# A change to a kernel

A Trainium2 kernel in Tile. Each change is traced through the code before it is run; then its result is given, and at the end why.

## The inputs

From the reference program:

~~~python
D_MODEL = 1024
BATCH = 1
SEQ = 1024
DEPTH = 1
N_MEM = 256
D_MIX = D_MODEL
ML_HEADS = 4
ML_DH = D_MIX // 2 // ML_HEADS
ML_W = ML_HEADS * ML_DH
ML_CHUNK = 64
CONV_W = 4
FX_HEADS = 8
FX_DH = (D_MIX - ML_W) // FX_HEADS
FX_W = FX_HEADS * FX_DH
Q_BLOCK = 128
X_HEADS = 4
X_DH = D_MODEL // X_HEADS
D_FF = 4 * D_MODEL
EPS = 1e-6
IN_SIZES = (2 * ML_W, ML_W, ML_W, ML_HEADS, ML_HEADS, FX_W, FX_W, FX_W, FX_HEADS)
IN_COLS = 4 * ML_W + 2 * ML_HEADS + 3 * FX_W + FX_HEADS
kernel_name = "hymba_mlstm_fox_hybrid"
_drawn_inputs = setup_inputs
def setup_inputs(seed: int = 0) -> dict:
    key = jax.random.key(seed)
    ks = jax.random.split(key, 24)
    f32 = jnp.float32
    def w(k, shape, fan_in):
        return jax.random.normal(k, shape, f32) * (fan_in ** -0.5)
    def gain(k, shape):
        return 1.0 + 0.1 * jax.random.normal(k, shape, f32)
    def small(k, shape):
        return 0.01 * jax.random.normal(k, shape, f32)
    return {
        "x": jax.random.normal(ks[0], (BATCH, SEQ, D_MODEL), f32),
        "mem": jax.random.normal(ks[1], (BATCH, N_MEM, D_MODEL), f32),
        "ln1": gain(ks[2], (DEPTH, D_MODEL)),
        "w_in": w(ks[3], (DEPTH, D_MODEL, IN_COLS), D_MODEL),
        "ml_conv_w": w(ks[4], (DEPTH, CONV_W, 2 * ML_W), CONV_W),
        "ml_conv_b": small(ks[5], (DEPTH, 2 * ML_W)),
        "ml_b_i": small(ks[6], (DEPTH, ML_HEADS)),
        "ml_b_f": 3.0 + 0.1 * jax.random.normal(ks[7], (DEPTH, ML_HEADS), f32),
        "ml_norm": gain(ks[8], (DEPTH, ML_W)),
        "fx_b_f": 3.0 + 0.1 * jax.random.normal(ks[9], (DEPTH, FX_HEADS), f32),
        "w_out": w(ks[10], (DEPTH, D_MIX, D_MODEL), D_MIX),
        "ln_x": gain(ks[11], (DEPTH, D_MODEL)),
        "ln_mem": gain(ks[12], (DEPTH, D_MODEL)),
        "w_xq": w(ks[13], (DEPTH, D_MODEL, D_MODEL), D_MODEL),
        "w_xkv": w(ks[14], (DEPTH, D_MODEL, 2 * D_MODEL), D_MODEL),
        "w_xo": w(ks[15], (DEPTH, D_MODEL, D_MODEL), D_MODEL),
        "ln2": gain(ks[16], (DEPTH, D_MODEL)),
        "w_ff1": w(ks[17], (DEPTH, D_MODEL, D_FF), D_MODEL),
        "w_ff2": w(ks[18], (DEPTH, D_FF, D_MODEL), D_FF),
        "ln_f": gain(ks[19], (D_MODEL,)),
    }
def setup_inputs(seed=0):
    import zlib
    import numpy as np
    out = dict(_drawn_inputs(seed))
    spreads = {}
    factors = {'ml_conv_b': 8.0,
     'ml_b_i': 64.0,
     'ml_b_f': 30.192,
     'fx_b_f': 31.696,
     'ln_x': 5.23,
     'ln_mem': 3.704}
    for name, (base, spread) in spreads.items():
        noise = np.random.default_rng([zlib.crc32(name.encode()), seed]).standard_normal(out[name].shape)
        drawn = base * np.exp(spread * noise) if base else spread * noise
        out[name] = __import__('jax').numpy.asarray(drawn.astype(out[name].dtype))
    for name, factor in factors.items():
        out[name] = (out[name] * factor).astype(out[name].dtype)
    return out
~~~

## The kernel

This version passes the check below. Parts that the changes do not touch are left out, as marked.

~~~python
from contextlib import ExitStack
import numpy as np
import concourse.bass as bass
import concourse.tile as tile
from concourse import mybir
from concourse._compat import with_exitstack
F32 = mybir.dt.float32
F32R = mybir.dt.float32r
AF = mybir.ActivationFunctionType
ALU = mybir.AluOpType
PSUM = bass.MemoryType.PSUM
DRAM = bass.MemoryType.DRAM
P = 128
T = 1024
TH = 512
D = 1024
KT = D // P
NM = 256
MLH = 4
FXH = 8
FXD = 64
XH = 4
# ... lines 23 to 34 left out
def hybrid_layer(ctx: ExitStack, tc: tile.TileContext, a: dict, out: bass.AP):
    nc = tc.nc
    v, s, g = nc.vector, nc.scalar, nc.gpsimd
    pool = ctx.enter_context(tc.tile_pool(name="sb", bufs=1))
    psum = ctx.enter_context(tc.tile_pool(name="ps", bufs=1, space=PSUM))
    dram = ctx.enter_context(tc.tile_pool(name="dr", bufs=1, space=DRAM))
# ... lines 41 to 44 left out
    def sb(tag, shape, bufs, dt=F32):
        return pool.tile(shape, dt, tag=tag, name=name(tag), bufs=bufs)
    def act(dt=F32R):
        return sb("act", [P, 8, TH], 7, dt)
    def quarters(dt=F32):
        t = act(dt).rearrange("p (i a) b -> p i (a b)", i=4)
        return [t[:, i] for i in range(4)]
    BUFS = dict(a=1, b=2, c=2, d=2, e=2, f=2, p=2, y=1)
    def w4(shape=(P, 1024), dt=F32):
        t = sb("w4", [P, 1024], 5, dt)[: shape[0]]
        return t.rearrange("p (a b) -> p a b", b=shape[2]) if len(shape) == 3 else t
    def z4():
        return sb("z4", [P, T + 3], 2)
    def w2(tag, n=512, dt=F32, p=P):
# ... lines 59 to 79 stand in the diff
    ones = const("ones", [P, 1])
    g.memset(ones, 1.0)
    ident = const("ident", [P, P])
    g.memset(ident, 1.0)
    g.affine_select(out=ident, in_=ident, pattern=[[-1, P]], compare_op=ALU.is_equal, fill=0.0, base=0, channel_multiplier=1)
# ... lines 85 to 90 left out
    half = const("half", [P, 8])
    g.memset(half, -0.5)
    vec = const("vec", [P, a["vec"].shape[1]])
    def split(hi, lo, src, scale=None):
        if scale is None:
            s.activation(hi, src, AF.Copy)
            return v.tensor_tensor(out=lo, in0=src, in1=hi.bitcast(F32), op=ALU.subtract)
        else:
            s.activation(hi, src, AF.Copy, scale=scale)
            return v.scalar_tensor_tensor(out=lo, in0=src, scalar=scale, in1=hi.bitcast(F32), op0=ALU.mult, op1=ALU.subtract)
    aid = [v]
    spare = {}
    def rotate(*tags):
        spare[tags] = spare.get(tags, -1) + 1
        return w2(tags[spare[tags] % len(tags)])
    def weights(src, n=1024):
        return weight_parts(weight_load(src, n))
    def weight_load(src, n=1024):
        raw = sb("wr", [P, 1024], 2)[:, :n]
        load(raw, src)
        return raw
    def weight_parts(raw):
        n = raw.shape[1]
        hi = sb("wh", [P, 1024], 3, F32R)[:, :n]
        lo = sb("wl", [P, 1024], 3, F32R)[:, :n]
        parts = 2 if aid[0] is g else 1
# ... lines 117 to 119 left out
        for i in range(parts):
            c = slice(i * n // parts, (i + 1) * n // parts)
            (v if i else aid[0]).tensor_tensor(out=lo[:, c], in0=raw[:, c], in1=hi[:, c].bitcast(F32), op=ALU.subtract)
        return hi, lo
    def mm3(ps, w, x, first, last, more=False):
        nc.tensor.matmul(ps, w[1], x[0], start=first, stop=False, skip_group_check=more)
        nc.tensor.matmul(ps, w[0], x[1], start=False, stop=False, skip_group_check=more)
        nc.tensor.matmul(ps, w[0], x[0], start=False, stop=last, skip_group_check=more)
# ... lines 128 to 137 stand in the diff
        v.tensor_scalar(out=t, in0=t, scalar1=-0.5, scalar2=1.5, op0=ALU.mult, op1=ALU.add)
        v.tensor_tensor(out=out_, in0=y, in1=t, op=ALU.mult)
    def spread(ps, cols, n):
        for t in range(n):
            nc.tensor.matmul(ps[:, t * P : (t + 1) * P], cols[:, t : t + 1].broadcast_to([P, P]), ident, start=True, stop=True)
# ... lines 143 to 145 left out
    def square_sum(acc, x, first, by=s, add=v):
        sq = acc if first else w2("c")[:, : x.shape[-1]]
        if by is s:
            s.activation(sq, x, AF.Square)
        else:
            by.tensor_tensor(out=sq, in0=x, in1=x, op=ALU.mult)
        if not first:
            add.tensor_tensor(out=acc, in0=sq, in1=acc, op=ALU.add)
    def rsqrt_row(acc, r, nt, parts=1, bank=None):
        bank = bank or ov_
        ps = bank()
        for t in range(nt):
            for e in range(parts):
                at = (e * nt + t) * P
                nc.tensor.matmul(ps[:, t : t + 1], acc[:, at : at + P], ones, start=e == 0, stop=e == parts - 1)
        rsqrt_cols(r, ps[:, :nt], 1.0 / D, nt)
        rb = bank()
        spread(rb, r, nt)
        return rb[:, : nt * P]
    row = const("row", [P, T])
    rcol = const("rcol", [P, 8])
    def proj(w, x, tiles, kn=KT, order=None, into=None):
        wv = both(w, lambda t: t.rearrange("p (k c) -> p k c", k=kn))
        for half, n in order or [(hf, n) for n in range(tiles) for hf in range(2)]:
            ps = mm() if into is None else into
            for k in range(kn):
                mm3(ps, both(wv, lambda t: t[:, k, n * P : (n + 1) * P]), both(x[half], lambda t: t[:, k]), k == 0, k == kn - 1)
            yield n, half, ps
    VEC = {}
    at = 0
    for n_, w_ in (("ln1", 8), ("ln_x", 8), ("ln_mem", 8), ("ln2", 8), ("ln_f", 8), ("conv_w", 32), ("conv_b", 8), ("ml_norm", 4), ("b_i", 1), ("b_f", 1)):
        VEC[n_] = at
        at += w_
# ... lines 179 to 202 stand in the diff
            mm3(ps[:, :NM], both(w, lambda t: t[:, k]), (hm[:, 0, k], hm[:, 1, k]), k == 0, k == KT - 1)
        lo = w2("p", NM)
        with tc.high_priority():
            v.tensor_tensor(out=lo, in0=ps[:, :NM], in1=row_m, op=ALU.mult)
        hi = w2("p", NM, F32R)
# ... lines 208 to 214 stand in the diff
            for k in range(KT):
                x = (hm[:, 0, k, t * P : (t + 1) * P], hm[:, 1, k, t * P : (t + 1) * P])
                mm3(ps, x, both(ws[k // 4], lambda z: z[:, k % 4]), k == 0, k == KT - 1)
            o = w2("p", dt=F32R).rearrange("p (e c) -> p e c", e=2)
            with tc.high_priority():
                split(o[:, 0], o[:, 1], ps, rcol_m[:, t : t + 1])
            load(vxd[hd, :, :, t], o.bitcast(F32))
    xa = act(F32)
# ... lines 223 to 288 stand in the diff
    for src, dst in ((slice(0, 4), 0), (slice(4, 16), 64)):
        n_ = src.stop - src.start
        split(wg[:, :, dst : dst + n_], wg[:, :, dst + 32 : dst + 32 + n_], wg_raw[:, :, src])
    lf, ii, e, q = (t[:GW] for t in quarters())
    for hf in range(2):
        ps = mm()
        for k in range(KT):
            for p_ in (1, 0):
                nc.tensor.matmul(ps, wg[:, k], h[hf][p_][:, k], start=k == 0 and p_ == 1, stop=k == KT - 1 and p_ == 0)
        sl = slice(hf * TH, hf * TH + TH)
        for dst, q0, b in ((ii, 0, "b_i"), (lf, 64, "b_f")):
# ... lines 300 to 306 stand in the diff
    poly = log1p_poly()
    v.tensor_scalar(out=q, in0=e, scalar1=poly[0], scalar2=poly[1], op0=ALU.mult, op1=ALU.add)
    v.tensor_tensor(out=q, in0=q, in1=e, op=ALU.mult)
    for c in poly[2:]:
        v.scalar_tensor_tensor(out=q, in0=q, scalar=c, in1=e, op0=ALU.add, op1=ALU.mult)
# ... lines 312 to 328 left out
    for dst, src in ((gcol, rel), (emc, top)):
        tps = ov_()
        for j in range(8):
            nc.tensor.transpose(tps[:, j * MLH : (j + 1) * MLH], src[0:MLH, j * P : (j + 1) * P], ident[:MLH, :MLH])
        s.activation(dst.rearrange("p a b -> p (a b)"), tps[:, : 8 * MLH], AF.Copy if dst is gcol else AF.Exp, scale=1.0 if dst is gcol else -1.0)
    decay = dram.tile([2, 2, GW, T], F32, name="decay")
    cut = (w4(dt=F32R)[:GW], w4(dt=F32R)[:GW])
    for sign in range(2):
# ... lines 337 to 411 stand in the diff
            cols = col("m", 8, 1)
            m0, self.m1, self.n, wc = (cols[:, i:j] for i, j in ((0, 1), (1, 2), (2, 3), (4, 8)))
            load(m0, rows[hd : hd + 1, TH - 1 : TH].broadcast_to([P, 1]))
            s.activation(wc, gcol[:, 0:4, hd], AF.Exp, bias=m0)
            v.tensor_scalar(out=wc, in0=wc, scalar1=float(P) ** -0.5, scalar2=None, op0=ALU.mult)
# ... lines 417 to 423 stand in the diff
            v.tensor_tensor(
                out=kw.rearrange("p (j c) -> p j c", j=4),
                in0=kt.rearrange("p (j c) -> p j c", j=4),
                in1=wc.rearrange("p (j o) -> p j o", o=1).broadcast_to([P, 4, P]),
                op=ALU.mult,
# ... lines 429 to 435 stand in the diff
            for j in range(4):
                nc.tensor.matmul(ps[:, 256:257], kw[:, j * P : (j + 1) * P], ones, start=j == 0, stop=j == 3, skip_group_check=True)
            c32 = w2("c", P)
            s.activation(c32, ps[:, P : 2 * P], AF.Copy)
            v.tensor_tensor(out=c32, in0=ps[:, 0:P], in1=c32, op=ALU.add)
            c2 = w2("y", 2 * P, F32R)
            self.c = c2[:, 0:P], c2[:, P:]
            v.tensor_copy(self.n, ps[:, 256:257])
            split(*self.c, c32)
        def carry(self):
            hd, q = self.hd, self.q
# ... lines 447 to 453 stand in the diff
            g.tensor_tensor(out=den, in0=q[0][:, TH:].bitcast(F32), in1=q[1][:, TH:].bitcast(F32), op=ALU.add)
            v.scalar_tensor_tensor(out=den, in0=den, scalar=self.n, in1=e, op0=ALU.mult, op1=ALU.mult)
            self.num1, self.den1 = num, den
        def half(self, hf):
# ... lines 458 to 470 stand in the diff
                s.activation(wt[:, c0:], nmb[:, c0:], AF.Exp, bias=gcol[:, j, hd : hd + 1])
                n_ = d0 * P + P - c0
                g.affine_select(out=wt[:, c0 : c0 + n_], in_=wt[:, c0 : c0 + n_], pattern=[[1, n_]], compare_op=ALU.is_ge, fill=0.0, base=c0 - d0 * P, channel_multiplier=-1)
                v.scalar_tensor_tensor(out=wt[:, c0:], in0=sp[:, c0:], scalar=float(P) ** -0.5, in1=wt[:, c0:], op0=ALU.mult, op1=ALU.mult)
                wh, wl = w2("d", dt=F32R), w2("e", dt=F32R)
# ... lines 476 to 482 left out
            if hf:
                nsb = self.num1
                v.tensor_tensor(out=nsb, in0=num, in1=nsb, op=ALU.add)
                s.activation(sq, nsb, AF.Square)
            else:
# ... lines 488 to 512 stand in the diff
                v.scalar_tensor_tensor(out=y, in0=og[:, hf * TH : hf * TH + TH], scalar=1.0, in1=y, op0=ALU.add, op1=ALU.mult)
                yh, yl = w2("y", dt=F32R), y.bitcast(F32R)
# ... lines 515 to 551 stand in the diff
                nc.tensor.matmul(sp[:, : c2 - c0], qs[:, it], kh[:, c0:c2], start=False, stop=c1 < wid)
                if c1 == wid:
# ... lines 554 to 591 stand in the diff
        for p_ in range(2):
            load(t[:, p_, : k1 - k0].bitcast(F32), mix[hf, p_, :, k0:k1])
        return [(t[:, 0, k], t[:, 1, k]) for k in range(k1 - k0)]
    def mix_tile(k, hf):
        t = w2("b", dt=F32R), w2("c", dt=F32R)
        for p_ in range(2):
            load(t[p_].bitcast(F32), mix[hf, p_, :, k])
        return t
    def out_proj(w_src, src, hf, sink):
        kn = len(src)
        per = w_src.shape[2] // (kn * P)
        for n in range(KT):
            if n % per == 0:
                w = both(weights(w_src[n // per], kn * per * P), lambda t: t.rearrange("p (k c) -> p k c", k=kn))
            at_ = n % per * P
# ... lines 607 to 609 left out
            sink(n, hf, ps)
            yield
    def half_sink(n, hf, ps):
        t = rotate("p", "a")
        load(t, a["x"][:, n, hf * TH : hf * TH + TH])
# ... lines 615 to 699 stand in the diff
        hi, lo = act(), act()
        acc = w2("b")
        def full_sink(n, hf, ps):
            t = rotate("p", "d", "e")
            load(t, x1d[hf, :, n])
            v.tensor_tensor(out=t, in0=ps, in1=t, op=ALU.add)
            done = load(x1d[hf, :, n], t)
# ... lines 707 to 713 left out
    def cross_head(hd, hf, oh, ol):
# ... lines 715 to 727 left out
        pts = [(w2("d", dt=F32R), w2("e", dt=F32R)) for _ in range(2)]
# ... lines 729 to 731 left out
        for i in range(4):
            sp = sps[i // 2]
# ... lines 734 to 747 left out
        for kk in range(2):
            n = 2 * hd + kk
            ov = ov_()
            for m in range(2):
                mm3(ov, both(vx_parts, lambda z: z[:, m, kk * P : (kk + 1) * P]), pts[m], m == 0, m == 1)
            split(oh[:, n], ol[:, n], ov)
    os_ = []
    for hf in range(2):
        oh, ol = act(), act()
        for hd in range(XH):
# ... lines 758 to 764 stand in the diff
        y = ys[hf]
        acc = w2("b")
        for n in range(KT):
            for _, _, ps in proj(weights(a["w_xo"][n]), os_, 1, order=[(hf, 0)]):
                t = rotate("p", "y", "a")
                load(t, x1d[hf, :, n])
                v.tensor_tensor(out=y[n], in0=ps, in1=t, op=ALU.add)
                square_sum(acc, y[n], n == 0)
            load(x2d[:, n // 2, n % 2, hf], y[n])
        if hf == 0:
            rbs.append(rsqrt_row(acc, col("r", 4), 4))
    NB = 8
# ... lines 777 to 786 stand in the diff
        t = act()
        return t[:, 0:4], t[:, 4:8]
    H = {c: h_tile() for c in ("11", "21")}
    def raw_pair(p_, n0, n1):
        raws = [sb("wr", [P, 1024], 2) if p_ % 2 else z4()[:, :1024] for _ in range(2)]
        for raw, n in zip(raws, (n0, n1)):
# ... lines 793 to 797 left out
    def left_up(p_, group):
# ... lines 799 to 802 left out
        hi, lo = (sb(t, [P, 1024], 3, F32R) for t in ("wh", "wl"))
# ... lines 804 to 816 left out
    raws = {}
# ... lines 818 to 821 left out
    for p_ in range(2, NP - 2):
# ... lines 823 to 826 left out
    for at, (p_, i) in enumerate(jobs):
# ... lines 828 to 834 left out
    def cut_h(c, hf, ks=range(4)):
# ... lines 836 to 848 left out
    parts = [[ys[hf][4 * i + k] for k in range(4)] for i in range(2) for hf in range(2)]
# ... lines 850 to 870 left out
    class Pair:
# ... lines 872 to 874 left out
        def add(self, out_, ps, x):
            v.tensor_tensor(out=out_, in0=ps, in1=x, op=ALU.add)
        def run(self, i, l):
            r = H[RIGHTS[i]]
            at_ = {1: "a", 2: "a", 5: "c", 3: "c", 6: "b", 7: "b", 4: "b"}[i]
# ... lines 880 to 909 left out
    def put(dst, x):
        hi = rotate("d", "e").bitcast(F32R)
# ... lines 912 to 917 left out
        to = lambda c: [right[b][ORDER.index(c), :, p_, k] for p_ in range(2)]
# ... lines 919 to 939 left out
    for at, (p_, i) in enumerate(jobs):
# ... lines 941 to 951 left out
    after = [None]
    def left(src):
        q = sb("wr", [P, 1024], 2)
        after[0] = load(q, src)
        q = q.rearrange("p (q c) -> p q c", q=4)
        q21, q11, q12, q22 = (q[:, i] for i in range(4))
        sums = z4()[:, :1024].rearrange("p (q c) -> p q c", q=4)
# ... lines 959 to 963 left out
        hs, ls = (sb(t, [P, 1024], 3, F32R).rearrange("p (q c) -> p q c", q=4) for t in ("wh", "wl"))
# ... lines 965 to 979 left out
    steps = [(b, m) for b in range(NB - 1) for m in range(4)]
# ... lines 981 to 989 left out
        for i, hf in ((0, 1), (1, 0)):
            g.tensor_tensor(out=x[:, i, hf], in0=x[:, i, hf], in1=x[:, 1, 1], op=op)
    for at, (b, m) in enumerate(steps):
# ... lines 993 to 1026 left out
    def finish(acc, hf, c0, wid, parts):
        rb = rsqrt_row(acc, col("r", wid // P), wid // P, parts, bank)
        at_ = slice(hf * TH + c0, hf * TH + c0 + wid)
# ... lines 1030 to 1035 left out
    for hf, c0, c1, order in ((0, 0, TH, range(KT)), (1, 0, 256, range(KT)), (1, 256, TH, (6, 7, 4, 5, 2, 3, 0, 1))):
        wid = c1 - c0
        parts = 1 if wid == TH else 2
        acc = w2("b")
# ... lines 1040 to 1059 left out
def _layout(i):
# ... lines 1061 to 1063 left out
    w_in = f("w_in")[0]
# ... lines 1065 to 1068 left out
    quarters = lambda w: np.ascontiguousarray(w.reshape(2, 2, 128, -1, 2, 128)[[0, 0, 1, 1], :, :, :, [1, 0, 0, 1]].transpose(3, 2, 0, 1, 4)).reshape(-1, 128, 1024)
    pad = lambda x: np.pad(x, (0, 128 - x.size))[:, None]
    vec = np.concatenate(
        [vc(f(n).reshape(-1)) for n in ("ln1", "ln_x", "ln_mem", "ln2", "ln_f")]
        + [f("ml_conv_w")[0].reshape(4, 8, 128).transpose(2, 1, 0).reshape(128, 32)]
        + [vc(f("ml_conv_b")[0]), vc(f("ml_norm")[0]), pad(f("ml_b_i")[0]), pad(np.concatenate([f("ml_b_f")[0], f("fx_b_f")[0]]))],
        axis=1,
    )
# ... lines 1077 to 1107 left out
~~~

## The check

Each version is built for the chip and then run in the instruction-level simulator with its race detector on. The run must end, and the outputs must be finite and agree with the reference within bounds. A version can fail by a data race, a semaphore race, a deadlock, NaN or inf, wrong values, a read of memory that it has not written, or a refusal by the build. The simulator fills memory that was never written with NaN and refuses most reads of bytes that still belong to an earlier tile. Tile gives a tile its slot at its first write; tiles of one tag take their slots in the order in which the code first writes them, while other ready work may be reordered; a deadlock over slots is found when the kernel is built.

## Change 1, to the kernel above

~~~diff
--- before.py
+++ after.py
@@ -59,21 +59,22 @@
         return sb("r_" + tag, [P, 512], BUFS[tag], dt)[:p, :n]
     def col(tag, n=1, bufs=3):
         return sb("c_" + tag, [P, 8], bufs)[:, :n]
-    PBUFS = dict(sc=3, mm=1, m2=1, tp=2, ov=1)
+    PBUFS = dict(mm=2, sc=1, fs=2, tp=1, fo=1, ov=1)
     def ps_tile(tag):
         return psum.tile([P, 512], F32, tag=tag, name=name(tag), bufs=PBUFS[tag])
+    banks = dict(mm=["mm"], sc=["sc"], tp=["tp"])
+    turn = {}
+    def in_turn(use):
+        turn[use] = turn.get(use, -1) + 1
+        return ps_tile(banks[use][turn[use] % len(banks[use])])
     def sc():
-        return ps_tile("sc")
+        return in_turn("sc")
     def tp():
-        return ps_tile("tp")
+        return in_turn("tp")
     def ov_():
         return ps_tile("ov")
-    turn = [0]
-    banks = ["mm", "tp", "m2", "tp"]
     def mm():
-        tag = banks[turn[0] % len(banks)]
-        turn[0] += 1
-        return ps_tile(tag)
+        return in_turn("mm")
     def const(n, shape, dt=F32):
         return pool.tile(shape, dt, tag=n, name=n, bufs=1)
     load = nc.sync.dma_start
@@ -128,10 +129,14 @@
     def both(pair, f):
         return f(pair[0]), f(pair[1])
     def rsqrt_cols(out_, sums, scale, n):
+        for _ in rsqrt_steps(out_, sums, scale, n):
+            pass
+    def rsqrt_steps(out_, sums, scale, n):
         var = col("var", n)
         v.tensor_scalar(out=var, in0=sums, scalar1=scale, scalar2=EPS, op0=ALU.mult, op1=ALU.add)
         y = col("y", n)
         g.tensor_tensor(out=y, in0=var, in1=half[:, :n], op=ALU.pow)
+        yield
         t = col("t", n)
         v.tensor_tensor(out=t, in0=y, in1=y, op=ALU.mult)
         v.tensor_tensor(out=t, in0=t, in1=var, op=ALU.mult)
@@ -179,24 +184,23 @@
     load(vec, a["vec"])
     kxd = dram.tile([XH, P, 2, 2, NM], F32, name="kxd")
     vxd = dram.tile([XH, P, 2, 2, NM], F32, name="vxd")
-    hmd = dram.tile([P, 2, KT, NM], F32, name="hmd")
     row_m = const("row_m", [P, NM])
     rcol_m = const("rcol_m", [P, 2])
+    hm = act().rearrange("p a b -> p (a b)").rearrange("p (e k c) -> p e k c", e=2, k=KT)
     def mem_prepare():
         acc = w2("b")
+        raws = []
         for i in range(KT // 2):
-            raw = w2("f")
-            load(raw.rearrange("p (k c) -> p k c", k=2), a["mem"][:, 2 * i : 2 * i + 2])
-            square_sum(acc, raw, i == 0)
-            hi = w2("p", dt=F32R)
+            raws.append(w2("fe"[i % 2]))
+            load(raws[i].rearrange("p (k c) -> p k c", k=2), a["mem"][:, 2 * i : 2 * i + 2])
+        for i, raw in enumerate(raws):
             for e in range(2):
                 c = slice(e * NM, e * NM + NM)
-                gain = vec[:, VEC["ln_mem"] + 2 * i + e :][:, 0:1]
-                split(hi[:, c], raw[:, c].bitcast(F32R), raw[:, c], gain)
-            for p_, t in enumerate((hi.bitcast(F32), raw)):
-                load(hmd[:, p_, 2 * i : 2 * i + 2], t.rearrange("p (k c) -> p k c", k=2))
-        s.activation(row_m, rsqrt_row(acc, rcol_m, 2, 2), AF.Copy)
-    def mem_keys(hm, n):
+                k = 2 * i + e
+                split(hm[:, 0, k], hm[:, 1, k], raw[:, c], vec[:, VEC["ln_mem"] + k :][:, 0:1])
+            square_sum(acc, raw, i == 0)
+        return acc
+    def mem_keys(n):
         w = both(weights(a["w_xk"][n]), lambda t: t.rearrange("p (k c) -> p k c", k=KT))
         ps = mm()
         for k in range(KT):
@@ -208,7 +212,7 @@
         split(hi, lo.bitcast(F32R), lo)
         load(kxd[n // 2, :, 0, n % 2], hi.bitcast(F32))
         load(kxd[n // 2, :, 1, n % 2], lo)
-    def mem_values(hm, hd):
+    def mem_values(hd):
         ws = [both(weights(a["w_xv"][hd, i]), lambda t: t.rearrange("p (k c) -> p k c", k=4)) for i in range(2)]
         for t in range(2):
             ps = mm()[:, :NM]
@@ -223,66 +227,52 @@
     xb = act(F32)
     xs = [[t[:, k] for k in range(KT)] for t in (xa, xb)]
     h = [(act(), act()), (act(), act())]
-    mlqk = dram.tile([MLH, P, 4, T], F32, name="mlqk")
-    ogd = dram.tile([MLH, P, T], F32, name="ogd")
+    accs = [w2("d"), w2("d")]
+    def load_x(hf, k):
+        load(xs[hf][k], a["x"][:, k, hf * TH : hf * TH + TH])
+    def norm_x(hf):
+        rb = rsqrt_row(accs[hf], col("r", 4), 4)
+        sl = slice(hf * TH, hf * TH + TH)
+        s.activation(row[:, sl], rb, AF.Copy)
+        for k in range(KT):
+            v.scalar_tensor_tensor(out=xs[hf][k], in0=xs[hf][k], scalar=vec[:, VEC["ln1"] + k :][:, 0:1], in1=row[:, sl], op0=ALU.mult, op1=ALU.mult)
+            split(h[hf][0][:, k], h[hf][1][:, k], xs[hf][k])
+    s.activation(row_m, rsqrt_row(mem_prepare(), rcol_m, 2, 2), AF.Copy)
+    for n in range(8):
+        mem_keys(n)
+        for k in (2 * n, 2 * n + 1):
+            load_x(*divmod(k, KT))
+            square_sum(accs[k // KT], xs[k // KT][k % KT], k % KT == 0, add=g)
+        if n == 4:
+            norm_x(0)
+    wg_raw = z4()[:, : KT * 16].rearrange("p (k c) -> p k c", k=KT)
+    load(wg_raw, a["w_gate"])
+    for n in range(XH):
+        mem_values(n)
+        if n == 0:
+            norm_x(1)
     mvd = dram.tile([MLH, P, 8, 2 * P], F32, name="mvd")
     fvd = dram.tile([FXH, P, 8, 2 * FXD], F32, name="fvd")
     fqk = dram.tile([2, 2, 4, P, T], F32, name="fqk")
     def values_sink(dst, n, dim):
         def sink(t, c, ps):
-            o = rotate("b", "a", "d", "e", "f").bitcast(F32R).rearrange("p (h e c) -> p h e c", h=n, e=2)
-            split(o[:, :, 0], o[:, :, 1], ps.rearrange("p (h c) -> p h c", h=n), rcol[:, t : t + 1])
+            o = rotate("b", "d", "e", "f").bitcast(F32R).rearrange("p (h e c) -> p h e c", h=n, e=2)
+            split(o[:, :, 0], o[:, :, 1], ps.rearrange("p (h c) -> p h c", h=n))
             load(dst[n * c : n * c + n, :, t].rearrange("h p c -> p h c"), o.bitcast(F32).rearrange("p h e c -> p h (e c)"))
         return sink
     mv_sink = values_sink(mvd, 2, P)
     fv_sink = values_sink(fvd, 4, FXD)
-    def load_x(hf, i):
-        for k in range(4 * i, 4 * i + 4):
-            load(xs[hf][k], a["x"][:, k, hf * TH : hf * TH + TH])
-    def load_x(hf, k):
-        load(xs[hf][k], a["x"][:, k, hf * TH : hf * TH + TH])
-    raws = [sb("wr", [P, 1024], 2) for _ in range(2)]
-    for k in range(KT):
-        if k % 2 == 0:
-            c = slice(k % 4 * 256, k % 4 * 256 + 512)
-            load(raws[k // 4][:, c], a["w_mv"][0, k // 4, :, c])
-        load_x(0, k)
-    for k in range(KT):
-        load_x(1, k)
-    wg_raw = z4()[:, : KT * 16].rearrange("p (k c) -> p k c", k=KT)
-    load(wg_raw, a["w_gate"])
-    ws = [(sb("wh", [P, 1024], 3, F32R), sb("wl", [P, 1024], 3, F32R)) for _ in range(2)]
-    tiles = [[ps_tile(t)[:, 0:256] for t in ts] for ts in (("mm", "tp", "m2", "tp"), ("sc", "sc", "sc", "mm"))]
-    accs = [w2("b") for _ in range(2)]
-    def cut_x(hf, k):
-        split(h[hf][0][:, k], h[hf][1][:, k], xs[hf][k], vec[:, VEC["ln1"] + k :][:, 0:1])
-    def first_values(hf, k, t):
-        w = both(ws[k // 4], lambda z: z[:, k % 4 * 256 : k % 4 * 256 + 256])
-        mm3(tiles[hf][t], both(h[hf], lambda z: z[:, k, t * P : (t + 1) * P]), w, k == 0, k == KT - 1)
-    def factors(hf):
-        s.activation(row[:, hf * TH : hf * TH + TH], rsqrt_row(accs[hf], rcol[:, 4 * hf : 4 * hf + 4], 4), AF.Copy)
-    for k in range(KT):
-        c = slice(k % 4 * 256, k % 4 * 256 + 256)
-        s.activation(ws[k // 4][0][:, c], raws[k // 4][:, c], AF.Copy)
-        (g if k % 2 == 0 and k else v).tensor_tensor(out=ws[k // 4][1][:, c], in0=raws[k // 4][:, c], in1=ws[k // 4][0][:, c].bitcast(F32), op=ALU.subtract)
-        cut_x(0, k)
-        square_sum(accs[0], xs[0][k], k == 0, g if k % 2 else s)
-        for t in range(4):
-            first_values(0, k, t)
-    factors(0)
-    for k in range(KT):
-        cut_x(1, k)
-    for t in range(4):
-        mv_sink(t, 0, tiles[0][t])
-    for ts in ((0, 1, 2), (3,)):
-        for k in range(KT):
-            for t in ts:
-                first_values(1, k, t)
-    for k in range(KT):
-        square_sum(accs[1], xs[1][k], k == 0)
-    factors(1)
-    for t in range(4, 8):
-        mv_sink(t, 0, tiles[1][t - 4])
+    def token_major(w_src, sink, c):
+        ws = [both(weights(w_src[c, i]), lambda t: t.rearrange("p (k c) -> p k c", k=4)) for i in range(2)]
+        for t in range(8):
+            hf, tt = divmod(t, 4)
+            ps = mm()[:, 0:256]
+            for k in range(KT):
+                x = both(h[hf], lambda z: z[:, k, tt * P : (tt + 1) * P])
+                mm3(ps, x, both(ws[k // 4], lambda z: z[:, k % 4]), k == 0, k == KT - 1)
+            sink(t, c, ps)
+            if t % 2:
+                yield
     GW = 12
     wg = w4((P, KT, P), F32R)
     g.memset(wg.bitcast(F32), 0.0)
@@ -300,7 +290,6 @@
             t = w2("c", p=GW)
             s.activation(t, ps[q0 + 32 : q0 + 32 + GW], AF.Copy)
             v.tensor_tensor(out=t, in0=ps[q0 : q0 + GW], in1=t, op=ALU.add)
-            v.tensor_tensor(out=t, in0=t, in1=row[:GW, sl], op=ALU.mult)
             v.tensor_scalar(out=dst[:, sl], in0=t, scalar1=vec[0:GW, VEC[b] : VEC[b] + 1], scalar2=None, op0=ALU.add)
     s.activation(e, lf, AF.Abs)
     s.activation(e, e, AF.Exp, scale=-1.0)
@@ -337,75 +326,67 @@
         split(cut[0], cut[1], cum, 1.0 - 2.0 * sign)
         for p_ in range(2):
             load(decay[sign, p_], cut[p_].bitcast(F32))
-    def token_major(w_src, sink, cs=(0, 1)):
-        for c in cs:
-            ws = [both(weights(w_src[c, i]), lambda t: t.rearrange("p (k c) -> p k c", k=4)) for i in range(2)]
-            for t in range(8):
-                hf, tt = divmod(t, 4)
-                ps = mm()[:, 0:256]
-                for k in range(KT):
-                    x = both(h[hf], lambda z: z[:, k, tt * P : (tt + 1) * P])
-                    mm3(ps, x, both(ws[k // 4], lambda z: z[:, k % 4]), k == 0, k == KT - 1)
-                sink(t, c, ps)
+    def some(steps, n):
+        for _ in range(n):
+            if next(steps, 0) == 0:
+                return
+    def merged(*threads):
+        done = [0] * len(threads)
+        while any(done[i] < n for i, (_, n) in enumerate(threads)):
+            i = min((i for i in range(len(threads)) if done[i] < threads[i][1]), key=lambda i: (done[i] + 0.5) / threads[i][1])
+            done[i] += 1
+            if next(threads[i][0], 0) == 0:
+                done[i] = threads[i][1]
+            else:
+                yield
     def conv_silu(n, dst):
         w = weights(a["w_in"][n])
         z = z4()
         g.memset(z[:, 0:3], 0.0)
         for _, hf, ps in proj(w, h, 1):
-            v.tensor_tensor(out=z[:, 3 + hf * TH : 3 + hf * TH + TH], in0=ps, in1=row[:, hf * TH : hf * TH + TH], op=ALU.mult)
+            s.activation(z[:, 3 + hf * TH : 3 + hf * TH + TH], ps, AF.Copy)
+            if hf == 0:
+                yield
         y = z4()[:, :T]
         cw = VEC["conv_w"] + 4 * n
-        v.tensor_scalar(out=y, in0=z[:, 0:T], scalar1=vec[:, cw : cw + 1], scalar2=vec[:, VEC["conv_b"] + n : VEC["conv_b"] + n + 1], op0=ALU.mult, op1=ALU.add)
+        s.activation(y, z[:, 0:T], AF.Identity, scale=vec[:, cw : cw + 1], bias=vec[:, VEC["conv_b"] + n : VEC["conv_b"] + n + 1])
         for j in range(1, 4):
             v.scalar_tensor_tensor(out=y, in0=z[:, j : j + T], scalar=vec[:, cw + j : cw + j + 1], in1=y, op0=ALU.mult, op1=ALU.add)
         t = z[:, 0:T]
         s.activation(t, y, AF.Tanh, scale=0.5)
         v.scalar_tensor_tensor(out=y, in0=t, scalar=1.0, in1=y, op0=ALU.add, op1=ALU.mult)
-        hi, lo = w4(dt=F32R), w4(dt=F32R)
-        split(hi, lo, y, 0.5)
-        load(dst[:, 0], hi.bitcast(F32))
-        load(dst[:, 1], lo.bitcast(F32))
+        split(*dst(), y, 0.5)
+        yield
     def fx_project(which, n):
         w = weights(a["w_in"][12 + 4 * which + n])
         for _, hf, ps in proj(w, h, 1):
-            lo = w2("p")
-            v.scalar_tensor_tensor(out=lo, in0=ps, scalar=1.0 if which else FXD ** -0.5, in1=row[:, hf * TH : hf * TH + TH], op0=ALU.mult, op1=ALU.mult)
-            hi = w2("p", dt=F32R)
-            split(hi, lo.bitcast(F32R), lo)
+            hi, lo = w2("p", dt=F32R), w2("p", dt=F32R)
+            split(hi, lo, ps, None if which else FXD ** -0.5)
             load(fqk[which, 0, n, :, hf * TH : hf * TH + TH], hi.bitcast(F32))
-            load(fqk[which, 1, n, :, hf * TH : hf * TH + TH], lo)
-    def ml_gate(hd):
-        og = w4()
-        for _, hf, ps in proj(weights(a["w_in"][8 + hd]), h, 1):
-            o = og[:, hf * TH : hf * TH + TH]
-            v.tensor_tensor(out=o, in0=ps, in1=row[:, hf * TH : hf * TH + TH], op=ALU.mult)
-            s.activation(o, o, AF.Tanh, scale=0.5)
-        load(ogd[hd], og)
-    token_major(a["w_mv"], mv_sink, (1,))
-    token_major(a["w_fv"], fv_sink)
-    mem_prepare()
-    for hd in range(MLH):
-        conv_silu(hd, mlqk[hd, :, 0:2])
-        fx_project(0, hd)
-        fx_project(1, hd)
-        conv_silu(MLH + hd, mlqk[hd, :, 2:4])
-        ml_gate(hd)
+            load(fqk[which, 1, n, :, hf * TH : hf * TH + TH], lo.bitcast(F32))
+            yield
     mix = dram.tile([2, 2, P, KT, TH], F32, name="mix")
     class Head:
         def __init__(self, hd):
             self.hd = hd
+            self.qk = []
+        def room(self, i):
+            if not self.qk:
+                self.qk += quarters(F32R)
+                self.q, self.k = self.qk[:2], self.qk[2:]
+            return (self.q, self.k)[i]
+        def gate(self):
+            self.og = w4()
+            for _, hf, ps in proj(weights(a["w_in"][8 + self.hd]), h, 1):
+                s.activation(self.og[:, hf * TH : hf * TH + TH], ps, AF.Tanh, scale=0.5)
+                yield
         def load(self):
             hd = self.hd
-            t = act()
-            for i in range(4):
-                load(t[:, 2 * i : 2 * i + 2].rearrange("p a b -> p (a b)").bitcast(F32), mlqk[hd, :, i])
-            qk = [t[:, 2 * i : 2 * i + 2].rearrange("p a b -> p (a b)") for i in range(4)]
-            self.q, self.k = qk[:2], qk[2:]
-            mv = [sb(t, [P, 1024], 3, F32R) for t in ("wh", "wl")]
+            mv = [w4(dt=F32R) for _ in range(2)]
             for i in range(2):
                 load(mv[i].bitcast(F32), mvd[hd, :, 4 * i : 4 * i + 4].rearrange("p t c -> p (t c)"))
             self.mv = [mv[j // 4][:, j % 4 * 256 : j % 4 * 256 + 256] for j in range(8)]
-            self.dens, self.sqs = col("dens", 8), col("sqs", 8)
+            self.dens, self.sqs = col("dens", 8, 2), col("sqs", 8, 2)
             self.nums = []
         def state(self):
             hd, k = self.hd, self.k
@@ -417,7 +398,8 @@
             v.tensor_scalar(out=self.m1, in0=m0, scalar1=-1.0, scalar2=None, op0=ALU.mult)
             kf = w2("c")
             g.tensor_tensor(out=kf, in0=k[0][:, :TH].bitcast(F32), in1=k[1][:, :TH].bitcast(F32), op=ALU.add)
-            kt = mm()
+            yield
+            kt = sc()
             for j in range(4):
                 nc.tensor.transpose(kt[:, j * P : (j + 1) * P], kf[:, j * P : (j + 1) * P], ident)
             kw = w2("c")
@@ -429,7 +411,8 @@
             )
             kh, kl = w2("d", dt=F32R), w2("e", dt=F32R)
             split(kh, kl, kw)
-            ps = mm()
+            yield
+            ps = sc()
             for j in range(4):
                 for t in (kl, kh):
                     nc.tensor.matmul(ps[:, 0:256], t[:, j * P : (j + 1) * P], self.mv[j], start=j == 0 and t is kl, stop=j == 3 and t is kh)
@@ -447,7 +430,8 @@
             e = w2("c")
             load(e, rows[hd : hd + 1, TH:].broadcast_to([P, TH]))
             s.activation(e, e, AF.Exp, bias=self.m1)
-            ps = mm()
+            yield
+            ps = sc()
             mm3(ps, self.c, both(q, lambda t: t[:, TH:]), True, True)
             num, den = w2("f"), w2("b")
             v.tensor_tensor(out=num, in0=ps, in1=e, op=ALU.mult)
@@ -458,13 +442,13 @@
             hd, q, k = self.hd, self.q, self.k
             nmb = w2("a")
             load(nmb, rows[hd : hd + 1, hf * TH : hf * TH + TH].broadcast_to([P, TH]))
-            num = ps_tile("mm")
+            num = ov_()
             acc = self.den1 if hf else w2("b")
             last = 4 * hf + 3
             for j in range(4 * hf, last + 1):
                 d0 = j - 4 * hf
                 c0 = min(d0 * P, 256)
-                sp = ps_tile("m2")
+                sp = sc()
                 ks = both(k, lambda z: z[:, j * P : (j + 1) * P])
                 mm3(sp[:, c0:], ks, both(q, lambda z: z[:, hf * TH + c0 : hf * TH + TH]), True, True)
                 wt = acc if j == 0 else w2("c")
@@ -488,25 +472,25 @@
                 nsb = w2("f")
                 s.activation(nsb, num, AF.Copy)
                 s.activation(sq, num, AF.Square)
-            ps = ps_tile("m2")
+            ps = sc()
             sum_cols(ps[:, 0:4], acc, 4)
             sum_cols(ps[:, 4:8], sq, 4)
             s.activation(self.dens[:, 4 * hf : 4 * hf + 4], ps[:, 0:4], AF.Abs)
             v.tensor_copy(self.sqs[:, 4 * hf : 4 * hf + 4], ps[:, 4:8])
             self.nums.append(nsb)
         def close(self):
-            hd, dens, sqs, fac = self.hd, self.dens, self.sqs, col("fac", 8)
-            og = w4()
-            load(og, ogd[hd])
+            hd, dens, sqs, fac = self.hd, self.dens, self.sqs, col("fac", 8, 2)
+            og = self.og
             v.tensor_tensor(out=dens, in0=dens, in1=emc[:, :, hd], op=ALU.max)
-            rd = col("rd", 8)
+            rd = col("rd", 8, 2)
             v.reciprocal(rd, dens)
             v.tensor_tensor(out=sqs, in0=sqs, in1=rd, op=ALU.mult)
             v.tensor_tensor(out=sqs, in0=sqs, in1=rd, op=ALU.mult)
-            rsqrt_cols(fac, sqs, 1.0 / P, 8)
+            yield from rsqrt_steps(fac, sqs, 1.0 / P, 8)
             v.tensor_tensor(out=fac, in0=fac, in1=rd, op=ALU.mult)
+            yield
             for hf in range(2):
-                fb = mm()
+                fb = sc()
                 spread(fb, fac[:, 4 * hf : 4 * hf + 4], 4)
                 y = self.nums[hf]
                 v.scalar_tensor_tensor(out=y, in0=y, scalar=vec[:, VEC["ml_norm"] + hd : VEC["ml_norm"] + hd + 1], in1=fb, op0=ALU.mult, op1=ALU.mult)
@@ -515,37 +499,36 @@
                 split(yh, yl, y, 0.5)
                 load(mix[hf, 0, :, hd], yh.bitcast(F32))
                 load(mix[hf, 1, :, hd], yl.bitcast(F32))
-    stacks = []
-    for _ in range(2):
-        t = act().rearrange("p a b -> p (a b)").rearrange("p (i c) -> p i c", i=4)
-        g.memset(t[0:FXD, 2:4].bitcast(F32), 0.0)
-        g.memset(t[32:34, 2].bitcast(F32), 1.0)
-        g.memset(t[0:2, 3].bitcast(F32), 1.0)
-        stacks.append(t)
-    def fx_load(hd):
+                yield
+    HQ = 256
+    groups = [(hd, i) for hd in range(FXH) for i in range(T // HQ)]
+    def fx_start():
+        global_ = {}
+        hs = act().rearrange("p a b -> p (a b)").rearrange("p (i c) -> p i c", i=4)
+        g.memset(hs[0:FXD, 2:4].bitcast(F32), 0.0)
+        g.memset(hs[32:34, 2].bitcast(F32), 1.0)
+        g.memset(hs[0:2, 3].bitcast(F32), 1.0)
+        pts = act(F32).rearrange("p a b -> p (a b)").rearrange("p (i d c) -> p i d c", i=2, d=2)
+        return hs, [pts[:, i] for i in range(2)]
+    def fx_load(hs, hd):
         n, e = divmod(hd, 2)
-        hs = stacks[hd % 2]
         rng = slice(e * FXD, e * FXD + FXD)
         lo_, up = slice(0, FXD), slice(FXD, P)
         for rows_, i, which, part in ((lo_, 0, 0, 0), (up, 0, 0, 1), (lo_, 1, 1, 0), (up, 1, 1, 0), (up, 2, 0, 0), (up, 3, 1, 1)):
             load(hs[rows_, i].bitcast(F32), fqk[which, part, n, rng, :])
         for at_, i, sign in ((0, 2, 0), (32, 3, 1)):
             load(hs[at_ : at_ + 2, i].bitcast(F32), decay[sign, :, MLH + hd, :])
-    fvs = {}
     def fv_load(hd):
-        fvs[hd] = w4((P, 8, P), F32R)
-        load(fvs[hd].bitcast(F32), fvd[hd])
-    def fx_scores(hd, hf):
-        pt = act(F32).rearrange("p a b -> p (a b)").rearrange("p (i c) -> p i c", i=4)
-        return pt, fx_score_tiles(hd, hf, pt)
-    def fx_score_tiles(hd, hf, pt):
-        qs, kh, qs2, kl = (stacks[hd % 2][:, i] for i in range(4))
-        for d in range(4):
-            i = 4 * hf + d
-            wid = (i + 1) * P
-            it = slice(i * P, (i + 1) * P)
+        t = w4((P, 8, P), F32R)
+        load(t.bitcast(F32), fvd[hd])
+        return t
+    def fx_scores(hs, i, pt):
+        qs, kh, qs2, kl = (hs[:, j] for j in range(4))
+        for d in range(2):
+            wid = (2 * i + d + 1) * P
+            it = slice(wid - P, wid)
             mxs, dens, rden = col("mx", 2), col("den", 2), col("rden")
-            parts = [(c0, min(c0 + 512, wid), sc()) for c0 in range(0, wid, 512)]
+            parts = [(c0, min(c0 + 512, wid), ps_tile("fs")) for c0 in range(0, wid, 512)]
             for e, (c0, c1, sp) in enumerate(parts):
                 c2 = max(c1, c0 + 256)
                 nc.tensor.matmul(sp[:, : c2 - c0], qs2[:, it], kl[:, c0:c2], start=True, stop=False)
@@ -554,38 +537,65 @@
                     nc.tensor.matmul(sp[:, c1 - c0 - P : c1 - c0], identb, causal, start=False, stop=True)
                 v.tensor_reduce(out=mxs[:, e : e + 1], in_=sp[:, : c1 - c0], axis=mybir.AxisListType.X, op=ALU.max, negate=True)
             mx, den = mxs[:, 0:1], dens[:, 0:1]
-            if hf:
+            if len(parts) == 2:
                 v.tensor_tensor(out=mx, in0=mx, in1=mxs[:, 1:2], op=ALU.min)
             for e, (c0, c1, sp) in enumerate(parts):
                 s.activation(pt[:, d, c0:c1], sp[:, : c1 - c0], AF.Exp, bias=mx, accum_out=dens[:, e : e + 1])
-            if hf:
+            if len(parts) == 2:
                 v.tensor_tensor(out=den, in0=den, in1=dens[:, 1:2], op=ALU.add)
             v.reciprocal(rden, den)
             g.tensor_scalar(out=pt[:, d, :wid], in0=pt[:, d, :wid], scalar1=rden, scalar2=1.0, op0=ALU.mult, op1=ALU.mult)
             yield
-    def fx_values(hd, hf, pt, om):
-        rng = slice(hd % 2 * FXD, hd % 2 * FXD + FXD)
-        last = 4 * hf + 3
-        ov = ov_()
-        for j in range(last + 1):
-            d0 = max(0, j - 4 * hf)
-            c0 = min(d0 * P, 256)
+    cuts_room = ["w4", "wh", "w4", "wl"]
+    def fx_values(i, pt, fv, ov):
+        for m in range(i + 1):
             ps = tp()
-            for d in range(d0, 4):
-                nc.tensor.transpose(ps[:, d * P : (d + 1) * P], pt[:, d, j * P : (j + 1) * P], ident)
-            p2 = w4(dt=F32R)
+            places = [(j, d) for j in range(2) for d in range(2) if m < i or d >= j]
+            for j, d in places:
+                at_ = (2 * j + d) * P
+                nc.tensor.transpose(ps[:, at_ : at_ + P], pt[:, d, (2 * m + j) * P : (2 * m + j + 1) * P], ident)
+            tag = cuts_room[0]
+            cuts_room.append(cuts_room.pop(0))
+            p2 = sb(tag, [P, 1024], 5 if tag == "w4" else 3, F32R)
             ph, pl = p2[:, :TH], p2[:, TH:]
-            if d0 == 3:
-                g.memset(ph[:, 256:384].bitcast(F32), 0.0)
-                g.memset(pl[:, 256:384].bitcast(F32), 0.0)
-            split(ph[:, d0 * P :], pl[:, d0 * P :], ps[:, d0 * P :])
-            vt = fvs[hd][:, j]
-            nc.tensor.matmul(ov[:, c0:], vt, pl[:, c0:], start=j == 0, stop=False)
-            nc.tensor.matmul(ov[:, c0:], vt, ph[:, c0:], start=False, stop=j == last)
+            if m == i:
+                for t in (ph, pl):
+                    g.memset(t[:, 256:384].bitcast(F32), 0.0)
+            for c in (slice(0, TH),) if m < i else (slice(0, 256), slice(384, TH)):
+                split(ph[:, c], pl[:, c], ps[:, c])
+            for j in range(2):
+                vt = fv[:, 2 * m + j]
+                c = slice(j * 256, j * 256 + 256)
+                nc.tensor.matmul(ov, vt, pl[:, c], start=m == 0 and j == 0, stop=False, skip_group_check=True)
+                nc.tensor.matmul(ov, vt, ph[:, c], start=False, stop=m == i and j == 1, skip_group_check=True)
             yield
-        t = w2("p")
-        s.activation(t[0:FXD], ov[FXD:], AF.Copy)
-        v.tensor_tensor(out=om[rng, hf * TH : hf * TH + TH], in0=ov[0:FXD], in1=t[0:FXD], op=ALU.add)
+    def fx_close(hd, hf, ov):
+        n, e = divmod(hd, 2)
+        rng = slice(e * FXD, e * FXD + FXD)
+        o, hi = w2("p"), w2("p", dt=F32R)
+        s.activation(o[0:FXD], ov[FXD:], AF.Copy)
+        v.tensor_tensor(out=o[0:FXD], in0=ov[0:FXD], in1=o[0:FXD], op=ALU.add)
+        split(hi[0:FXD], o[0:FXD].bitcast(F32R), o[0:FXD])
+        load(mix[hf, 0, rng, MLH + n], hi[0:FXD].bitcast(F32))
+        load(mix[hf, 1, rng, MLH + n], o[0:FXD])
+    def fox():
+        hs, pts = fx_start()
+        fx_load(hs, 0)
+        fv = fv_load(0)
+        yield from fx_scores(hs, 0, pts[0])
+        for at, (hd, i) in enumerate(groups):
+            if i == 3 and hd + 1 < FXH:
+                fx_load(hs, hd + 1)
+            if i % 2 == 0:
+                ov = ps_tile("fo")
+            threads = [(fx_values(i, pts[at % 2], fv, ov[:, i % 2 * HQ :][:, :HQ]), i + 1)]
+            if at + 1 < len(groups):
+                threads.append((fx_scores(hs, groups[at + 1][1], pts[(at + 1) % 2]), 2))
+            yield from merged(*threads)
+            if i % 2:
+                fx_close(hd, i // 2, ov)
+            if i == 3 and hd + 1 < FXH:
+                fv = fv_load(hd + 1)
     x1d = dram.tile([2, P, KT, TH], F32, name="x1d")
     def mix_load(k0, k1, hf):
         t = act().rearrange("p (e k) c -> p e k c", e=2)
@@ -615,85 +625,49 @@
         with tc.high_priority():
             v.tensor_tensor(out=t, in0=ps, in1=t, op=ALU.add)
         load(x1d[hf, :, n], t)
-    banks[:] = ["mm", "m2"]
-    fx_load(0)
-    fv_load(0)
-    fx_load(1)
-    fv_load(1)
     heads = [Head(hd) for hd in range(MLH)]
-    def first_half(hd):
-        heads[hd].load()
-        heads[hd].state()
-        yield
-        yield from heads[hd].half(0)
-    def second_half(hd):
-        heads[hd].carry()
-        yield
-        yield from heads[hd].half(1)
-        yield
-        heads[hd].close()
-    def memory():
-        hm = act().rearrange("p a b -> p (a b)").rearrange("p (e k c) -> p e k c", e=2, k=KT)
-        load(hm.bitcast(F32), hmd)
-        for n in range(8):
-            mem_keys(hm, n)
-            yield
-        for n in range(XH):
-            mem_values(hm, n)
-            yield
+    for c in range(2):
+        some(token_major(a["w_mv"], mv_sink, c), 9)
+    some(token_major(a["w_fv"], fv_sink, 0), 9)
+    for i in range(2):
+        some(fx_project(i, 0), 9)
+    heads[0].load()
     def first_out():
         for hf in range(2):
             src = mix_load(0, MLH, hf) + [mix_tile(k, hf) for k in range(MLH, MLH + KX)]
             yield from out_proj(a["w_out_a"], src, hf, half_sink)
-    mem_steps, out_steps = memory(), first_out()
-    def some(steps, n):
-        for _ in range(n):
-            if next(steps, 0) == 0:
-                return
-    def merged(*threads):
-        done = [0] * len(threads)
-        while any(done[i] < n for i, (_, n) in enumerate(threads)):
-            i = min((i for i in range(len(threads)) if done[i] < threads[i][1]), key=lambda i: (done[i] + 0.5) / threads[i][1])
-            done[i] += 1
-            if next(threads[i][0], 0) == 0:
-                done[i] = threads[i][1]
-    def fx_group(hd, hf, pt, om):
-        yield from fx_values(hd, hf, pt, om)
-        if hd % 2:
-            o = om[:, hf * TH : hf * TH + TH]
-            hi, lo = w2("y", dt=F32R), o.bitcast(F32R)
-            split(hi, lo, o)
-            load(mix[hf, 0, :, MLH + hd // 2], hi.bitcast(F32))
-            load(mix[hf, 1, :, MLH + hd // 2], lo.bitcast(F32))
-    SIDE = "AB.AB.AB.AB....."
-    groups = [(hd, hf) for hd in range(FXH) for hf in range(2)]
-    pt, steps = fx_scores(*groups[0])
-    some(steps, 9)
-    ml = 0
-    for at, (hd, hf) in enumerate(groups):
-        if hd % 2 == 0 and hf == 0:
-            om = z4()[:, :T]
-        threads = [(fx_group(hd, hf, pt, om), 9 if hf else 5)]
-        if at + 1 < len(groups):
-            pt, steps = fx_scores(*groups[at + 1])
-            threads.append((steps, 5))
-        if SIDE[at] in "AB":
-            threads.append(((first_half if SIDE[at] == "A" else second_half)(ml), 7))
-            ml += SIDE[at] == "B"
-        elif at < 11:
-            threads.append((mem_steps, 3))
-        else:
-            if at == 11:
-                threads.append((mem_steps, 4))
-            threads.append((out_steps, 2))
-        merged(*threads)
-        if hf and hd + 2 < FXH:
-            fx_load(hd + 2)
-            fv_load(hd + 2)
-    some(out_steps, 99)
-    aid[0] = v
-    banks[:] = ["mm", "tp", "m2", "tp"]
+    def both_halves(hd):
+        yield from heads[hd].state()
+        yield
+        yield from heads[hd].half(0)
+        yield from heads[hd].carry()
+        yield
+        yield from heads[hd].half(1)
+        if hd + 1 < MLH:
+            heads[hd + 1].load()
+    fox_steps = fox()
+    beside = [fx_project(0, 1), token_major(a["w_fv"], fv_sink, 1), fx_project(1, 2), fx_project(1, 3)]
+    after_ = [fx_project(1, 1), fx_project(0, 2), fx_project(0, 3), iter(())]
+    QUOTA = [(15, 6), (22, 7), (15, 6), (15, 14)]
+    def chained(*threads):
+        for t in threads:
+            yield from t
+    for hd in range(MLH):
+        hd_ = heads[hd]
+        first_ = chained(conv_silu(MLH + hd, lambda: hd_.room(1)), beside[hd], conv_silu(hd, lambda: hd_.room(0)))
+        threads = [(first_, 9 if hd == 1 else 7), (fox_steps, QUOTA[hd][0])]
+        if hd:
+            threads.append((heads[hd - 1].close(), 6))
+        for _ in merged(*threads):
+            pass
+        for _ in merged((chained(hd_.gate(), after_[hd]), 5 if hd < 3 else 3), (both_halves(hd), 16), (fox_steps, QUOTA[hd][1])):
+            pass
+    for _ in merged((heads[3].close(), 6), (fox_steps, 8)):
+        pass
+    for _ in merged((first_out(), 17), (fox_steps, 200)):
+        pass
     mix_fx = [mix_load(MLH + KX, KT, hf) for hf in range(2)]
+    banks.update(mm=["mm", "fs", "mm", "fo"], sc=["sc", "fs", "fs"], tp=["tp", "fo"])
     h2 = []
     mix_done = []
     for hf in range(2):
@@ -758,7 +732,6 @@
             cross_head(hd, hf, oh, ol)
         os_.append((oh, ol))
     x2d = dram.tile([P, KT // 2, 2, 2, TH], F32, name="x2d")
-    banks[:] = ["mm", "tp", "m2", "tp"]
     room = [t[:, c : c + TH] for t in (w4() for _ in range(5)) for c in (0, TH)] + [w2(t) for t in ("d", "e", "f") * 2]
     ys, rbs = [room[4:12], room[12:] + room[:4]], []
     for hf in range(2):
@@ -777,10 +750,10 @@
     ORDER = ("11", "t1", "t3", "t2", "21", "t4", "22")
     right = [dram.tile([7, P, 2, 2, TH], F32, name=f"right{b}") for b in range(NB - 1)]
     plain = dram.tile([4, P, 2, 2, TH], F32, name="plain")
-    cycle = ("sc", "mm", "tp", "sc", "m2", "tp", "sc", "ov")
+    cycle = ("sc", "mm", "tp", "fs", "mm", "fo", "fs", "ov")
     def bank():
-        turn[0] += 1
-        return ps_tile(cycle[turn[0] % 8])
+        turn["bank"] = turn.get("bank", 0) + 1
+        return ps_tile(cycle[turn["bank"] % 8])
     def sub(out_, x, y, by=v):
         by.tensor_tensor(out=out_, in0=x, in1=y, op=ALU.subtract)
     def h_tile():
~~~

### Trace

1. Hunks in diff order.
 - PSUM tags become mm=2, sc=1, fs=2, tp=1, fo=1, ov=1; `in_turn` picks tags from `banks`.
 - `rsqrt_steps` is a generator, and `rsqrt_cols` drains it.
 - `hm` is an `act` tile in SBUF; `hmd` goes. `mem_prepare` reads four raws on tags f and e.
 - `norm_x` scales x by the row factor before the cut into `h`, so `row` and `rcol` factors leave every sink.
 - `token_major`, `conv_silu`, `fx_project`, `gate` and `merged` become generators; q, k and the gate stay in SBUF.
 - `Head` moves to tag sc, `num` to ov, mv to w4.
 - Fox works in groups of 256 queries, with one `hs`, one `pts` and bank fo.
 - A new driver uses `QUOTA`; `banks.update` and `cycle` serve the later parts.

2. Banks: 2+1+2+1+1+1 = 8, which is all of PSUM. `cycle` names sc 1, mm 2, tp 1, fs 2, fo 1, ov 1, matching the bufs. No m2 remains in a printed line.

3. Memory part. raws i=0..3 take f,e,f,e, two slots each, so all four can live. `split(hm[:, 0, k], hm[:, 1, k], raw[:, c], ...)` leaves raw intact, so the later `square_sum` sums the unscaled input. `rsqrt_row(..., 2, 2)` reads acc columns (e*2+t)*128, that is, 0..511, all written. k = 2i+e covers 0..7.

4. x. Iteration n loads k=2n and 2n+1, so half 0 is complete after n=3 and `norm_x(0)` runs at n=4. Half 1 is complete after n=7, and `norm_x(1)` follows `mem_values(0)`. `accs` uses d slots until then, and `mem_keys` and `mem_values` use only p. GpSimd's add takes SBUF operands only. Is a row factor applied twice or lost? z, tanh, values, fx and the gate rows each lose exactly one multiplication, and the 0.125 scale of q stays in `FXD ** -0.5`.

5. act slots (7). At the start: hm, xa, xb, four of h = 7. `quarters()` is the eighth and follows the last uses of xa and hm. In the loop: four h + hs + pts + one head's q/k = 7. `room` for head hd+1 is written by a `conv_silu` that comes after `both_halves(hd)`, so the old q/k is dead. In `first_out` the h tiles are dead. Lines 312 to 328, which use the gate quarters, are left out.

6. w4 slots (5). mv 2 + fv 1 + og 1 + one cut p2 = 5. `heads[hd + 1].load()` follows `half(1)`, so the old mv is dead; og of head hd ends in `close`, before the next `gate`. `fv_load(hd + 1)` follows the last value step. Tags wh and wl (3): `token_major` holds two, a cut takes the third, and a cut dies within its step. Exactly full, but no further simultaneous holder appears.

7. Do quotas cut any thread short? `first_`: conv 2 + fx 2 + conv 2 = 6 yields, the seventh call ends it; with `token_major` 2+4+2 = 8, ninth ends it. Gate 2 + fx 2 = 4, quota 5. `close` yields 1+1+2 = 4, quota 6. `both_halves`: state 2, 1, half 4, carry 1, 1, half 4 = 13 if `half` yields once per j (that line is left out), ending on call 14 of 16. `fx_values` yields i+1 times and `fx_scores` twice, each with nothing but loop exit after the last yield.

8. Does fox read fqk or fvd before they are written? Fox has 2 opening yields and 18 per head (16 in the last, whose last group has no scores to run beside). `fx_load(2)` runs on call 33; n=1 is projected by the end of head 0's phases, at 21 calls. `fx_load(4)` is call 69; both n=2 projections are finished by call 65. `fx_load(6)` is call 105; n=3 is finished by 86. `fv_load(4)` is call 75; `token_major(w_fv, 1)` finishes by 43. Each writer precedes its reader in code, and Tile tracks the DRAM tile.

9. `first_out` starts after 108 fox calls. With keys 0.5/17 and (d+0.5)/200, fox makes six more first, reaching 114. `fx_close(5, 1)` is in call 111, so heads 0 to 5 are in `mix` by then. KX is left out; mix tiles take both b and both c slots if it is 2.

10. Fox arithmetic. i=0, m=0: places (0,0),(0,1),(1,1); columns 256:384 of ph and pl are memset, the rest split, so no unwritten byte reaches the matmul. i=2, m=0: all four transposes. i=3, m=3: keys 6 and 7 against queries 6 and 7, width up to 1024. `pt[:, d]` is written to wid=(2i+d+1)*128, and transposes read key tile at most 2i+d. Scores at wid=128 use c2=256; at 640 two parts, both fs banks; `len(parts) == 2` governs the second maximum.

11. Bank fo. Group i even writes columns 0:256, odd 256:512. The odd group's `start=True` clears bits over the whole bank. Could that break the even group? The even group's `stop` comes before it in code, both are TensorE, and the Trainium skill's PSUM page says the clear takes bits and not data; matmuls complete in issue order. Within a group both j write the same 256 columns, with start only at m=0, j=0, pl. `fx_close` reads after both.

12. Single `hs`: scores of (hd,3) are traced in group 2's merge; `fx_load(hs, hd+1)` comes at i=3 before scores of (hd+1,0). The zero and one rows are not overwritten by the loads except at the decay rows.

13. w2 tag f (2 slots). `nums` of a head are two f tiles, live until `close`. At hd=1, `close(0)` runs beside `token_major(w_fv, 1)`, whose sink rotates b,d,e,f. 24 earlier calls make t=0 b and t=3 f. Keys: t=2,3 run at 3.5/9=0.389, `close` hf=0 at 2.5/6=0.417. So t=3 asks for f while both nums still have later reads. Is this a deadlock? The write waits for `close`, which needs sc, y, fac columns and og. sc has no blocked earlier user, y was freed in `carry`, and nothing in `close` reads fvd, mm or that f tile. `close` is ready work that may pass the blocked sink; its nums die after the `mix` stores. t=7 comes at 0.611, after 0.583. No cycle, only a wait, provided the scheduler passes it.

14. Correction to a possible worry in 13: the blocked sink also holds an mm bank, and conv waits for mm; fox uses fs, tp, fo, so `close` still depends on neither.

15. Other small tags. ov: only `num` during the loop. y: c2 in `state`, yh in `close`, never overlapping. p: pairs die within a step. z4: z and y of one conv. c: kf and e cross a yield, and no neighbour in those merges uses c. dens and sqs have 2 buffers for two heads.

16. Later parts: sc takes sc,fs,fs and mm takes mm,fs,mm,fo. Two consecutive sc tiles always have distinct slots. Which banks `cross_head` takes is in left-out lines, `ov_` apart.

17. Operands: Identity with per-partition scale and bias on ScalarE is legal; the new VectorE ops have one PSUM input; GpSimd touches SBUF only.

18. Nothing found fails with certainty. The riskiest new access is the f tile at t=3, closed by `close` taking, beside column tiles, sc and y alone; next is the shared fo bank, closed by queue order. The forecast is a pass, with residual risk of a slot deadlock.

Verdict before the run: it passes the check (chance of passing: 73 in 100).

### Result

The version passed the check.

## Why change 1 passed

A near version read memory that it had not written, or went out of bounds:

~~~text
RuntimeError: Attempt to read data for sbuf tensor row_m_83 (id: 13) accessed memory that's uninitialized
~~~

From that version to this one:

~~~diff
--- before.py
+++ after.py
@@ -238,9 +238,7 @@
             v.scalar_tensor_tensor(out=xs[hf][k], in0=xs[hf][k], scalar=vec[:, VEC["ln1"] + k :][:, 0:1], in1=row[:, sl], op0=ALU.mult, op1=ALU.mult)
             split(h[hf][0][:, k], h[hf][1][:, k], xs[hf][k])
-    acc_m = mem_prepare()
+    s.activation(row_m, rsqrt_row(mem_prepare(), rcol_m, 2, 2), AF.Copy)
     for n in range(8):
         mem_keys(n)
-        if n == 0:
-            s.activation(row_m, rsqrt_row(acc_m, rcol_m, 2, 2), AF.Copy)
         for k in (2 * n, 2 * n + 1):
             load_x(*divmod(k, KT))
~~~

`mem_keys` multiplies its product by `in1=row_m`, and `row_m` is a constant tile that one instruction fills. The first easy place to break is therefore the order in which the code sets these down. In the passing version `s.activation(row_m, rsqrt_row(mem_prepare(), rcol_m, 2, 2), AF.Copy)` stands before `for n in range(8):`, so `mem_keys(0)` reads a tile that an earlier line writes, and Tile orders the read after that write.

The near version kept `acc_m = mem_prepare()`, called `mem_keys(n)`, and filled `row_m` only afterwards, under `if n == 0:`. Its first call read `row_m` with no earlier write for Tile to tie it to. The message names `row_m_83` as uninitialized, and the differing lines move only its write, with the `rsqrt_row` call that feeds it. The rule comes from the code and the message together: Tile follows accesses in the order they are written, so a later write cannot feed an earlier read.

`mem_values` scales by `rcol_m`, which the same `rsqrt_row` call fills; it runs after the loop in both versions. The squares are still summed from the unscaled raws, since `split` writes only into `hm`.

On a chip. No chip run of this version is shown, and a pass in the simulator leaves that open.

The trace in hindsight. The forecast was right, but no step checked the near fault's place. Step 3 follows `acc` into `rsqrt_row` and stops; `row_m` and its reader `mem_keys` go untested.

Step 16, "Two consecutive sc tiles always have distinct slots", is too strong: an mm tile also takes fs, so an sc, mm, sc run on fs can return to the first slot once it is free.

The recounts of steps 7 to 9 agree with the printed code: fox calls 33, 69, 75, 105, and 114 with `fx_close(5, 1)` in call 111. The pass settles step 13's doubt for this build: the f slot wait at t=3 is no deadlock.

Step 15 names `kf` and `e` as the c tiles that cross a yield and misses `kw`, which crosses the second yield of `state`; no neighbour in that merge uses c, so its conclusion stands.

Steps 5, 7, 9 and 16 leaned on left-out lines.

To carry over. When a change moves or inlines the preparation of a scale tile, check that the line filling it stands in the code before the first call whose body reads it, because Tile ties a read only to earlier writes.
